# A change to a kernel

A Trainium2 kernel in raw Bass. Each change is traced through the code before it is run; then its result is given, and at the end why.

## The inputs

From the reference program:

~~~python
D_MODEL = 1024
BATCH = 1
SEQ = 256
DEPTH = 2
CHUNK = 64
PLE_DIM = 256
N_A = DEPTH // 2
N_B = DEPTH - N_A
POOL_WINDOWS = (2, 4, 8, 16)
N_POOL_GROUPS = len(POOL_WINDOWS)
POOL_GROUP_DIM = D_MODEL // N_POOL_GROUPS
POOL_WMAX = max(POOL_WINDOWS)
SB_HEADS = 16
SB_HEAD_DIM = D_MODEL // SB_HEADS
SB_SCALE = SB_HEAD_DIM ** -0.5
Q_BLOCK = 128
EPS = 1e-6
MLA_HEADS = 8
MLA_NOPE = 64
MLA_ROPE = 32
MLA_V = 64
MLA_QK = MLA_NOPE + MLA_ROPE
MLA_Q_RANK = 256
MLA_KV_RANK = 128
ROPE_THETA = 10000.0
MOBA_HEADS = 8
MOBA_HEAD_DIM = 64
MOBA_W = MOBA_HEADS * MOBA_HEAD_DIM
MOBA_BLOCK = 256
MOBA_TOPK = 3
MOBA_Q_CHUNK = 16
S5_GROUP = 16
S5_GROUPS = D_MODEL // S5_GROUP
S5_STATE = 64
S5_CHUNK = 128
DT_MIN = 1e-3
DT_MAX = 1e-1
D_FF = 4 * D_MODEL
N_EVEN = (DEPTH + 1) // 2
N_ODD = DEPTH // 2
IN_SIZES = [MLA_Q_RANK, MLA_KV_RANK, MLA_ROPE, MOBA_W, MOBA_W, MOBA_W]
IN_COLS = sum(IN_SIZES)
IN_SPLITS = [int(v) for v in np.cumsum(IN_SIZES)[:-1]]
def setup_inputs(seed=0):
    out = dict(first_inputs(seed))
    for name, value in second_inputs(seed + 1).items():
        if name != "x":
            out[name + "_2"] = value
    return out
def setup_inputs(seed=0):
    import zlib
    import numpy as np
    out = dict(_drawn_inputs(seed))
    spreads = {}
    factors = {'a_norm': 2.715,
     'a_scale': 3.822,
     'kv_norm': 5.144,
     'k_norm': 8.0,
     'b_norm': 5.034,
     'b_q_norm': 8.0,
     'mix_norm_g_2': 6.69,
     'g_cq_2': 8.0,
     'g_ckv_2': 8.0,
     'g_qn_mla_2': 8.0,
     'g_kn_mla_2': 8.0,
     'g_qn_moba_2': 8.0,
     'g_kn_moba_2': 8.0,
     'lam_re_2': 64.0,
     'lam_im_2': 34.816,
     'log_dt_2': 39.88,
     'b_re_2': 46.808,
     'b_im_2': 50.288,
     'c_re_2': 48.664,
     'c_im_2': 51.8,
     'ffn_norm_g_2': 8.0}
    for name, (base, spread) in spreads.items():
        noise = np.random.default_rng([zlib.crc32(name.encode()), seed]).standard_normal(out[name].shape)
        drawn = base * np.exp(spread * noise) if base else spread * noise
        out[name] = __import__('jax').numpy.asarray(drawn.astype(out[name].dtype))
    for name, factor in factors.items():
        out[name] = (out[name] * factor).astype(out[name].dtype)
    return out
~~~

## The kernel

This version passes the check below. Parts that the changes do not touch are left out, as marked.

~~~python
from contextlib import ExitStack
import concourse.bass as bass
from concourse import mybir
F32 = mybir.dt.float32
BF16 = mybir.dt.bfloat16
F32R = mybir.dt.float32r
ALU = mybir.AluOpType
ACT = mybir.ActivationFunctionType
AX_X = mybir.AxisListType.X
P = 128
S, D = 256, 1024
NT = S // P
KC = D // P
EPS = 1e-6
WINDOWS = (2, 4, 8, 16)
RING = 2
PARTS = 3
BLK = 4096
NH = 16
HD = 64
MH, MQK, MNOPE, MROPE = 8, 96, 64, 32
G, GI, GP = 64, 16, 64
GH, GQ = 2, 32
L = 8
NC = S // L
FB = 8
FC = 8
NB = FC * 2 * 4 * GI
QS = (0, 2, 1, 3)
# ... lines 30 to 32 left out
UG_BLOCKS = (0, 2, 1, 3)
# ... lines 34 to 37 left out
PLE_STEPS = {2: 5, 4: 4, 6: 5}
HID_BANKS = (2, 2)
LATE_INPUTS = ("o1", "o2")
# ... lines 41 to 47 stand in the diff
            "d_skip": 8, "g_cq": 2, "g_ckv": 1, "k_norm": 1, "q_norm": 1, "qn_mla": 1, "kn_mla": 1,
            "qn_moba": 1, "kn_moba": 1}
# ... lines 50 to 74 left out
    half = MROPE // 2
# ... lines 76 to 87 left out
class Units:
    def __init__(self):
        self.at, self.bank, self.before, self.by, self.count = {}, [], [], [], []
        self.last, self.turn, self.banks, self.high = {}, 0, list(range(8)), {}
    def add(self, name, freed_by, bank=None):
        if freed_by == "av":
            self.high[name] = len(self.high) + 1
            freed_by = "v"
        if bank is None:
            bank = self.banks[self.turn % len(self.banks)]
            self.turn += 1
        q = len(self.bank)
        assert name not in self.at, name
        self.at[name] = q
        self.bank.append(bank)
        self.before.append(self.last.get(bank))
        self.by.append(freed_by)
        self.count.append(self.by.count(freed_by))
        self.last[bank] = q
    def done(self, name):
        return self.at[name] + 1
    def emptied(self, name):
        return self.count[self.at[name]]
    def freed_in_order(self, names):
        counts = sorted(self.count[self.at[name]] for name in names)
        for name, count in zip(names, counts):
            self.count[self.at[name]] = count
def gemm(u, stage, blocks, freed_by):
    for nb in range(blocks):
        for t in range(NT):
            u.add((stage, nb, t), freed_by)
def turned(u, stage, n=4):
    for k in range(n):
        u.add(("T", stage, k), "va"[k % 2])
def turned_in_two(u, stage, units=range(4)):
    for k in units:
        u.add(("T", stage, k), "av")
def rolled(u, stage, following, freed_by):
    for nb in range(2):
# ... lines 127 to 132 left out
def plan():
# ... lines 134 to 143 left out
    for nb in range(2):
# ... lines 145 to 162 left out
    def sums(c):
# ... lines 164 to 188 left out
    for nb in range(2):
# ... lines 190 to 206 left out
    u.banks, u.turn = [4, 5, 6, 7], 0
    u.add(("rmap", 0), "v", bank=0)
    for b in range(5):
        if b < 4:
            u.add(("ug", b), "v", bank=4 + b)
# ... lines 212 to 230 stand in the diff
def soft_plan(u):
    u.add(("wv", 0, 0), "a", bank=2)
    for k in range(2):
        u.add(("T", "qmla", k), "a", bank=4 + 2 * k)
# ... lines 235 to 257 left out
def mlp_plan(u, layer):
    for k in (2, 3):
        u.add(("T", ("ffn", layer), k), "av", bank=k - 2)
    u.banks, u.turn = [4, 5, 6, 7], 2
# ... lines 262 to 276 left out
    if layer == 0:
        for f in range(IN_MLP, FC):
            for half in range(GH):
                u.add(("taps", f, half), "v", bank=2 * (f - IN_MLP) + half)
        for f in range(TURNS_IN_MLP, FC):
# ... lines 282 to 287 stand in the diff
    out = []
    a_in, a_out, w_kv, b_in, b_out = w["a_w_in"][0], w["a_w_out"][0], w["w_kv"], w["b_w_in"][0], w["b_w_out"][0]
    def add(name, parts, reader):
        out.append((name, parts, reader))
    def two(name, a, base, unit):
        for nb in range(2):
# ... lines 294 to 301 left out
    for nb in range(2):
# ... lines 303 to 310 left out
    add("wk", [(0, cols(w_in, 928, 1440))], ("wk", 0, 1))
    add("wv", [(0, cols(w_in, 1440, 1952))], ("wv", 0, 1))
    two("w_o", w["w_o_2"][0], 0, "w_o")
# ... lines 314 to 320 stand in the diff
    for name, h in (("gate", 0), ("val", 1), ("gate", 1)):
        glu(name, h)
    mlp_loads(w, add, cols, 1)
# ... lines 324 to 332 left out
def program(nc, w, out):
# ... lines 334 to 336 left out
    slot = {name: n % RING for n, (name, _, _) in enumerate(blocks)}
    done = u.done
# ... lines 339 to 351 stand in the diff
    size = {name: 8 * 416 if name == "wc" else BLK for name in split_names}
    with ExitStack() as ctx:
        def sb(name, shape, dt=F32):
            return ctx.enter_context(nc.sbuf_tensor(name, shape, dt))
        def sem(name):
            return ctx.enter_context(nc.semaphore(name))
        bank_all = ctx.enter_context(nc.psum_tensor("bank", [P, 8 * 512], F32))
# ... lines 359 to 364 stand in the diff
        xg_at = nc.alloc_sbuf_tensor_at("xg_at", [P, 8 * S], F32, offset=nc.sbuf_base)
        hidT_hi = sb("hidT_hi", [P, 4, S], F32R)
        hidT_lo = sb("hidT_lo", [P, 4, S], F32R)
        sp_hi = nc.alloc_sbuf_tensor_at("sp_hi", [P, 4, 384], F32R, offset=nc.sbuf_base + 4 * 2048)
        work = sb("work", [P, 12288])
        sp_lo = nc.alloc_sbuf_tensor_at("sp_lo", [P, 4, 384], F32R, offset=nc.sbuf_base + 4 * 1536)
        aux = sb("aux", [P, 5504])
        ring = sb("ring", [P, RING, BLK])
        split_at = nc.sbuf_base
        whi = sb("whi", [P, PARTS, BLK // 2], F32R)
        wlo = sb("wlo", [P, PARTS, BLK // 2], F32R)
# ... lines 376 to 383 left out
        allneg = sb("allneg", [P, P])
# ... lines 385 to 406 left out
        block_landed = [[sem(f"block_landed{i}{half}") for half in "ab"] for i in range(RING)]
        (pe_done, act_emptied, dve_emptied, tables_landed, p_landed, pools_landed, vecs_landed,
# ... lines 409 to 413 left out
         act_step, dve_step, pool_step, out_stored) = (
            sem(n) for n in (
# ... lines 416 to 423 left out
        val_landed = [sem(f"val_landed{b}") for b in range(2)]
        toep_landed = [sem(f"toep_landed{s}") for s in range(4)]
        readout_stored, taps_stored = ([sem(f"{n}_stored{b}") for b in range(2)] for n in ("readout", "taps"))
        x_half_landed = [sem(f"x_half_landed{b}") for b in range(2)]
        piece_landed = [sem(f"piece_landed{kk}") for kk in range(4)]
        ident_landed, piece_high, piece_low = (sem(n) for n in ("ident_landed", "piece_high", "piece_low"))
        ple_landed, lam_landed = sem("ple_landed"), sem("lam_landed")
# ... lines 431 to 448 stand in the diff
            return vcols[0:rows, VEC_AT[name] + c:VEC_AT[name] + c + 1]
        def weights(name, k, n, at=0):
            return ring[:, slot[name], at:at + k * n].rearrange("p (k n) -> p k n", k=k)
        def tok(at, n=D):
            return work[:, at:at + NT * n].rearrange("p (t n) -> p t n", t=NT)
        def bank(name):
            return ps[u.bank[u.at[name]]]
# ... lines 456 to 458 left out
        ident, tneg = const("ident"), const("tneg")
# ... lines 460 to 498 left out
        spun, crossed, driven = (aux[:, 2240 + 1024 * n:3264 + 1024 * n].rearrange("p (r m c) -> p r m c", r=2, m=4)
                                 for n in range(3))
# ... lines 501 to 508 stand in the diff
        ybuf = work[:, 10240:12288].rearrange("p (c s) -> p c s", c=KC)
        block = ctx.enter_context(nc.Block())
        @block.sync
        def _(sp):
            def toep_in(part, pairs=(0, 1)):
# ... lines 514 to 520 stand in the diff
                for pair in pairs:
                    for s in range(4):
                        rows = bass.AP(tensor=w["scratch_taps"].tensor, ap=[[1024, GI], [64, L], [1, 512]],
                                       offset=((2 * part + pair) * P + 32 * s) * 1024 + 64)
                        if part or pair:
                            sp.wait_ge(toep_landed[s], 16 * (2 * part + pair))
                        sp.dma_start(spare[:, pair, toep_slot[part], 512 * s:512 * s + 512], rows)\
                            .then_inc(toep_landed[s], 16)
            first = blocks[0][1][0][1]
            sp.dma_start(x[:, :, 0:512], w["x"].rearrange("b (t p) n -> p (b t) n", p=P)[:, :, 0:512])\
                .then_inc(x_half_landed[0], 16)
            for kk in range(4):
                sp.dma_start(ring[:, 0, 512 * kk:512 * kk + 512], first[:, kk]).then_inc(piece_landed[kk], 16)
            sp.dma_start(x[:, :, 512:D], w["x"].rearrange("b (t p) n -> p (b t) n", p=P)[:, :, 512:D])\
# ... lines 535 to 544 stand in the diff
                if n == 0:
                    continue
                if name == "w_group":
                    ple_in(0)
                if name == ("k", 0):
# ... lines 550 to 555 stand in the diff
                    for t in range(NT):
                        for nb in range(2):
                            sp.wait_ge(dve_emptied, u.emptied(("acc", 0, 2 * t + nb)))
                            at = 64 * nb + 16 * t
                            sp.dma_start(xch[at:at + 16, :, :], x[:, t, 512 * nb:512 * nb + 256]).then_inc(x_chunked, 16)
                    sp.wait_ge(x_chunked, 16 * 8)
# ... lines 562 to 580 stand in the diff
                            for l in range(2):
                                sp.dma_start(p_tok[:, l], w["p"][l, 0].rearrange("(t p) n -> p t n", p=P))\
                                    .then_inc(p_landed, 16)
                    continue
                if n >= RING:
                    before, _, reader = blocks[n - RING]
                    if before in order:
                        sp.wait_ge(low_made, 2 * order[before] + 2)
                    else:
                        sp.wait_ge(pe_done, done(reader))
                if name[0] == "readout":
                    for b in range(2):
                        sp.wait_ge(readout_stored[b], 32 * (name[1] + 1))
                    for q, (at, src) in enumerate(parts):
                        if name[1] and q < 2:
                            sp.wait_ge(toep_landed[q], 64)
# ... lines 597 to 609 stand in the diff
                    dst = ring[0:rows, slot[name], at:at + cols]
                    if len(src.shape) > 2:
                        dst = dst.rearrange("p (k n) -> p k n", k=src.shape[1])
                    sp.dma_start(dst, src).then_inc(block_landed[slot[name]][0], 16)
            rows_out = out.rearrange("b (t p) n -> p (b t) n", p=P)
            for k, (t, c0, c1) in enumerate(OUT_PIECES):
                sp.wait_ge(dve_emptied, u.emptied(("acc", 1, k)))
                sp.dma_start(rows_out[:, t, c0:c1], x[:, t, c0:c1]).then_inc(out_stored, 16)
            sp.wait_ge(out_stored, 16 * len(OUT_PIECES))
        @block.tensor
        def _(pe):
            def begin(name):
                before = u.before[u.at[name]]
                if before is not None and u.by[before] == "a":
                    pe.wait_ge(act_emptied, u.count[before])
                elif before is not None:
                    pe.wait_ge(dve_emptied, u.count[before])
                return bank(name)
            def emptied(name):
                if u.by[u.at[name]] == "a":
                    pe.wait_ge(act_emptied, u.emptied(name))
                else:
                    pe.wait_ge(dve_emptied, u.emptied(name))
            def weights_here(name, first=False):
                pe.wait_ge(block_landed[slot[name]][0], landed[name, 0] - (16 if first else 0))
                if name[0] == "readout":
                    pe.wait_ge(block_landed[slot[name]][1], landed[name, 1] - (16 if first else 0))
            def turn(stage, src, units=range(4), width=P, chunks=8, ready=None):
                for k in units:
                    b = begin(("T", stage, k))
                    if ready:
                        ready(k)
                    for cc in range(2):
                        c = 2 * k + cc
                        if c < chunks:
                            for t in range(NT):
                                last = pe.transpose(b[0:width, cc * S + t * P:cc * S + t * P + P],
                                                    src[:, t, c * width:(c + 1) * width], ident)
                    last.then_inc(pe_done, 1)
            def three(bank_cols, parts, at, w_high, w_low, first, last):
                high, low = parts
                pe.matmul(bank_cols, high[:, at[0], at[1]], w_high, start=first, stop=False)
                pe.matmul(bank_cols, high[:, at[0], at[1]], w_low, start=False, stop=False)
                return pe.matmul(bank_cols, low[:, at[0], at[1]], w_high, start=False, stop=last)
# ... lines 654 to 660 stand in the diff
                    g = 2 * order[name] + half
                    w_high, w_low = part_views(g, 4, width)
                    if not pieces:
                        pe.wait_ge(low_made, g + 1)
                    late = half and nb == 0 and turned_by in LATE_INPUTS
                    for t, part, kks in ((0, 0, (0, 1)), (1, 0, (0, 1)), (0, 1, (2, 3)), (1, 1, (2, 3))) if late else (
                            (0, 1, range(4)), (1, 1, range(4))):
                        if half == 0:
                            banks[t] = begin((stage, nb, t))
                        for kk in kks:
                            k = 4 * half + kk
                            if pieces and t == 0:
                                pe.wait_ge(low_made if kk == 3 else piece_low, half + 1 if kk == 3 else 3 * half + kk + 1)
                            if turned_by == "o1" and nb == 0 and t == 0 and k % 2 == 0:
# ... lines 675 to 684 stand in the diff
                            last.then_inc(pe_done, 1)
                            if amid and t == 0:
                                amid()
                        elif half:
                            continue
                        elif t:
                            last.then_inc(first_used, 1)
                        elif first:
                            first()
                    if between and half == 0:
                        between()
            def x_has(stage):
                return lambda k: emptied((stage, k // 2, 1))
            def x_gated(before):
                return lambda k: pe.wait_ge(x_updated, before + (2 if k < 2 else 4))
# ... lines 700 to 712 left out
            for stage in ("u", "za"):
                for nb in range(2):
                    product(stage, nb, (stage, nb), turned_by="a" if stage == "u" else None, pieces=(stage, nb) == ("u", 0),
                            first=(lambda: turn("a", x, units=(2, 3), ready=x_landed)) if (stage, nb) == ("u", 0) else None)
# ... lines 717 to 1038 left out
            def constant_products(name, count, width):
                idle = begin(name)
                for _ in range(count):
                    pe.matmul(idle[0:width, 0:width], hT_hi[:, 0, 0:width], hT_hi[:, 1, 0:width], start=True, stop=True,
                              skip_group_check=True)
# ... lines 1044 to 1079 left out
            def tap_product(n):
                b = begin(("toep", n))
                part, half = n // 2, n % 2
                wt = [spare[:, pair, toep_slot[part], :].rearrange("p (s j m h o) -> p s j m h o", s=4, j=L, m=2, h=GH)
                      for pair in range(2)]
                for s in range(4):
                    for q in range(4):
                        rows = slice(32 * QS[q], 32 * QS[q] + 32)
# ... lines 1088 to 1091 left out
            def read_out(part, halves, quarters):
                wr = weights(("readout", part), 32, P)
                for s in range(4):
                    for r in range(2):
                        for half in halves:
                            rows = slice(GP * half, GP * half + GP)
                            for q in quarters:
                                to = slice(32 * QS[q], 32 * QS[q] + 32)
                                last = pe.matmul(bank(("state_out", 2 * part + half))[to, s * P:(s + 1) * P],
                                                 states[rows, 8 * (4 * part + q) + 4 * r + s, :], wr[rows, 8 * q + 4 * r + s, :],
                                                 start=False, stop=(r == 1), skip_group_check=True)
                            if s == 3 and r == 1 and q == 3:
# ... lines 1104 to 1145 stand in the diff
            steps_done = [0]
            def link(ins):
                steps_done[0] += 1
                ins.then_inc(act_step, 1)
                act.wait_ge(act_step, steps_done[0])
            def filled(name):
                act.wait_ge(pe_done, done(name))
                return bank(name)
            def copy_out(name, dst, src=None, scale=1.0, func=ACT.Copy):
                b = filled(name)
                act.activation(dst, b[:, :] if src is None else src, func, scale=scale).then_inc(act_emptied, 1)
            def turned_out(stage, pairs, units=(1, 3), width=P):
                for k in units:
# ... lines 1159 to 1168 left out
                    ins.then_inc(act_emptied, 1)
            def turned_high(stage, name, units=range(4)):
                for k in units:
# ... lines 1172 to 1174 left out
                    else:
                        for cc in range(2):
                            ins = act.activation(hT_hi[:, 2 * k + cc, :], b[:, cc * S:cc * S + S], ACT.Copy,
                                                 scale=gain(name, 2 * k + cc))
                    ins.then_inc(high_turned, 1)
# ... lines 1180 to 1191 stand in the diff
                        act.wait_ge(f2_done, reader_of[before][1] + 1)
                    else:
                        act.wait_ge(pe_done, done(reader_of[before]))
                if name[0] in gained:
                    for kk in range(4):
                        n = slice(512 * kk, 512 * kk + 512)
                        ins = act.activation(whi[at][:, n], ring[:, slot[name], cols][:, n], ACT.Copy,
# ... lines 1199 to 1205 stand in the diff
                    fill(g)
            def squares_of_x(m):
# ... lines 1208 to 1422 left out
            def hidden_high(layer, n):
                to = hid_parts(n)[0]
# ... lines 1425 to 1472 left out
            for t in range(NT):
                for nb in range(2):
                    act.wait_ge(dve_emptied, u.emptied(("acc", 0, 2 * t + nb)))
# ... lines 1476 to 1482 left out
            for n in (2, 3):
                l = 4 * UG_BLOCKS[n]
# ... lines 1485 to 1521 stand in the diff
                refill(("val", hh), 1)
                refill(("gate", hh), 0)
                if hh:
# ... lines 1525 to 1531 left out
        def _(dve):
            steps_done = [0]
            def link(ins):
                steps_done[0] += 1
                ins.then_inc(dve_step, 1)
                dve.wait_ge(dve_step, steps_done[0])
            def filled(name):
                dve.wait_ge(pe_done, done(name))
                return bank(name)
            def emptied(name):
                dve.wait_ge(act_emptied, u.emptied(name))
# ... lines 1543 to 1565 left out
            def fill(g):
                name, cols, at = half_of(g)
# ... lines 1568 to 1577 left out
            def refill(name, half):
                g = 2 * order[name] + half + PARTS
                if g < 2 * len(split_names):
                    fill(g)
            def refill_piece(name, half, kk):
                g = 2 * order[name] + half + PARTS
                _, _, at = half_of(g)
# ... lines 1585 to 2136 left out
            dve.wait_ge(regrouped_by_act, 2)
            for b in range(2):
                dve.wait_ge(taps_stored[b], 32)
# ... lines 2140 to 2158 stand in the diff
                refill(("gate", hh), 0)
                if hh:
                    turned_low(("ffn", 1), "ffn1", (0, 1))
# ... lines 2162 to 2167 left out
        def _(pool):
# ... lines 2169 to 2201 left out
            for f in range(FC):
# ... lines 2203 to 2208 left out
                if f >= 2:
                    pool.wait_ge(pe_done, done(("taps", f - 2, 1)))
# ... lines 2211 to 2213 left out
                if f:
                    pool.wait_ge(pe_done, done((("f1", 0, f), 0, 0)))
                to = readouts[f % 2].rearrange("p x (k o) -> p x k o", k=L + 1)
# ... lines 2217 to 2220 left out
                pool.tensor_tensor(to, ar, c.unsqueeze(2).broadcast_to([P, 8, L + 1, GI]), ALU.mult).then_inc(pool_step, 1)
# ... lines 2222 to 2225 left out
                pool.tensor_tensor(to, to, at, ALU.subtract).then_inc(readouts_made, 1)
                pool.wait_ge(readouts_made, f + 1)
                pool.dma_start(w["scratch_readout"][:, 1024 * f:1024 * f + 1024]
                               .rearrange("p (x n) -> p x n", x=8), readouts[f % 2][:, :, GI:GI + P])\
# ... lines 2230 to 2235 stand in the diff
    import numpy as np
    def both(re, im):
# ... lines 2238 to 2244 left out
    cols = np.zeros((4, 32, 2, FC, GH), np.float32)
# ... lines 2246 to 2277 left out
    for name, shape in (("readout", (P, 2 * BLK)), ("taps", (FC // 2, P, 1024))):
# ... lines 2279 to 2283 left out
~~~

## The check

Each version is built for the chip and then run in the instruction-level simulator with its race detector on. The run must end, and the outputs must be finite and agree with the reference within bounds. A version can fail by a data race, a semaphore race, a deadlock, NaN or inf, wrong values, a read of memory that it has not written, or a refusal by the build. The simulator fills memory that was never written with NaN and refuses most reads of bytes that still belong to an earlier tile.

## Change 1, to the kernel above

~~~diff
--- before.py
+++ after.py
@@ -41,7 +41,7 @@
 LATE_TURN = 1
 REACH = 144
 WARM, HOLD = 9, 5
-KEEP = (37, 12, 5)
+KEEP = (37, 12, 6)
 SPLIT = ("u", "za", "a_out", "gate0", "k", "v", "q", "zb", "b_out", "gate1", "wc", "wq", "wk", "wv", "w_o",
          "val", "gate", "f1", "f2")
 VEC_ROWS = {"a_norm": 8, "a_scale": 8, "kv_norm": 8, "b_norm": 8, "mix0": 8, "ffn0": 8, "mix1": 8, "ffn1": 8,
@@ -212,19 +212,26 @@
         if b >= 2:
             u.add(("inject", b - 2), "v", bank=2 + b)
     u.add(("inject", 3), "v", bank=7)
-    for part in range(2):
-        for n in (2 * part, 2 * part + 1):
-            u.add(("toep", n), "", bank=n)
-        for n in (2 * part, 2 * part + 1):
-            u.add(("state_out", n), "v" if n == 2 else "a", bank=n)
-    for b in range(4):
-        u.add(("state_outT", b), "a")
-    u.banks, u.turn = list(range(8)), 0
+    for n in (0, 1):
+        u.add(("toep", n), "", bank=n)
+    for n in (0, 1):
+        u.add(("state_out", n), "a", bank=n)
+    for n in (2, 3):
+        u.add(("toep", n), "", bank=n)
+    for b in (0, 1):
+        u.add(("state_outT", b), "a", bank=4 + b)
+    for n in (2, 3):
+        u.add(("state_out", n), "v" if n == 2 else "a", bank=n)
+    for b in (2, 3):
+        u.add(("state_outT", b), "a", bank=4 + b)
     for h in range(2):
-        gemm(u, ("val", h), 1, "v")
+        for t in range(NT):
+            u.add((("val", h), 0, t), "v", bank=2 * h + t)
         if h:
-            turned_in_two(u, ("ffn", 1), (0, 1))
-        gemm(u, ("gate", h), 1, "a")
+            for k in range(2):
+                u.add(("T", ("ffn", 1), k), "av", bank=6 + k)
+        for t in range(NT):
+            u.add((("gate", h), 0, t), "a", bank=t if h else 4 + t)
     u.freed_in_order([("T", ("ffn", 1), 0), ("T", ("ffn", 1), 1), (("val", 1), 0, 0), (("val", 1), 0, 1)])
     mlp_plan(u, 1)
     return u
@@ -282,6 +289,9 @@
             for k in range(2):
                 u.add(("wT", f, k), "a", bank=4 + 2 * ((f - TURNS_IN_MLP) % 2) + k)
     u.banks, u.turn = list(range(8)), 4
+def glu_rows(w, base, part, half):
+    rows = w["w_glu_2"][0][512 * half:512 * half + 512, base:base + 512]
+    return rows.rearrange("(q a r) n -> a r q n", q=KC // 2, a=2)[part]
 def loads(w):
     def cols(a, c0, c1):
         return a[:, c0:c1].rearrange("(k p) n -> p k n", p=P)
@@ -314,7 +324,7 @@
     mlp_loads(w, add, cols, 0)
     def glu(name, h):
         base = 512 * h + (D if name == "gate" else 0)
-        add((name, h), [(0, cols(w["w_glu_2"][0], base, base + 512))], ((name, h), 0, 1))
+        add((name, h), [(0, [glu_rows(w, base, part, b) for b in range(GH)]) for part in range(2)], ((name, h), 0, 1))
     for half in range(2):
         add(("readout", half), [(1024 * q, w["scratch_readout"][:, half * BLK + 1024 * q:half * BLK + 1024 * q + 1024])
                                 for q in range(4)], ("state_out", 2 * half + 1))
@@ -339,13 +349,17 @@
     split_names = [name for name, _, _ in blocks if name[0] in SPLIT or name in SPLIT]
     split_names.insert(split_names.index(("f2", 0, FB - 1)) + 1, ("val", 0))
     order = {name: n for n, name in enumerate(split_names)}
+    early_gate = 2 * order["val", 0] + 1
+    split_halves = [(name, half) for name in split_names for half in range(2)]
+    split_halves[early_gate:early_gate + 2] = split_halves[early_gate + 1], split_halves[early_gate]
+    at_half = {pair: g for g, pair in enumerate(split_halves)}
     landed, arrived = {}, [[0, 0] for _ in range(RING)]
     for name, parts, _ in blocks:
         counts = arrived[slot[name]]
         for half in range(2 if name in order or name[0] == "readout" else 1):
             if name == ("u", 0) and half == 0:
                 continue
-            counts[half] += 16 if name in order else 32 if name[0] == "readout" else 16 * len(parts)
+            counts[half] += 16 * len(parts) if name in order else 32 if name[0] == "readout" else 16 * len(parts)
             landed[name, half] = counts[half]
     reader_of = {name: reader for name, _, reader in blocks}
     reader_of["val", 0] = (("val", 0), 0, 1)
@@ -359,6 +373,7 @@
         ps = [bank_all[:, 512 * i:512 * i + 512] for i in range(8)]
         x = sb("x", [P, NT, D])
         h = sb("h", [P, NT, D])
+        hT_raw = nc.alloc_sbuf_tensor_at("hT_raw", [P, 2, KC * S], F32, offset=nc.sbuf_base)
         hT = sb("hT", [P, 2, KC, S], F32R)
         hT_hi, hT_lo = hT[:, 0], hT[:, 1]
         ple_rows = nc.alloc_sbuf_tensor_at("ple_rows", [P, 2, D], F32, offset=nc.sbuf_base)
@@ -431,18 +446,21 @@
         high_made, low_made, high_turned, inv_ready, gelu_high, relu_ready, first_used, exps_ready = (
             sem(n) for n in ("high_made", "low_made", "high_turned", "inv_ready", "gelu_high", "relu_ready",
                              "first_used", "exps_ready"))
-        regrouped_by_act, first_gelus = sem("regrouped_by_act"), sem("first_gelus")
+        regrouped_by_act = sem("regrouped_by_act")
         sp_high, sp_low = sem("sp_high"), sem("sp_low")
         abs_ready, oz_high, oz_ready = (sem(n) for n in ("abs_ready", "oz_high", "oz_ready"))
         hid_made, hid_high, hid_low = sem("hid_made"), sem("hid_high"), sem("hid_low")
         gained = {"k": "kv_norm", "v": "kv_norm", "q": "b_norm", "zb": "b_norm"}
         def half_of(g):
-            name = split_names[g // 2]
+            name, half = split_halves[g]
             n = size[name] // 2
-            return name, slice(n * (g % 2), n * (g % 2) + n), (slice(None), g % PARTS, slice(0, n))
+            return name, slice(n * half, n * half + n), (slice(None), g % PARTS, slice(0, n))
         def raw_rows(g):
             name, cols, _ = half_of(g)
-            return val_rows[:, g % 2, :] if name == ("val", 0) else ring[:, slot[name], cols]
+            return val_rows[split_halves[g][1]] if name == ("val", 0) else ring[:, slot[name], cols]
+        def split_rows(v, g):
+            early = split_halves[g] == (("val", 0), 0)
+            return v.rearrange("p (a n) -> p a n", a=2) if early else v
         def const(name):
             return cst[:, CONST_AT[name]:CONST_AT[name] + CONST_COLS[name]]
         def gain(name, c=0, rows=P):
@@ -501,8 +519,8 @@
         faded = pT[:, :, :, :].rearrange("p l k s -> p (l k s)").rearrange("p (r m c) -> p r m c", r=2, m=4)
         waves = h
         fades = sig[:, :, :].rearrange("p b (x c) -> p (b x) c", c=NC)
-        toep_slot = [(2 * order["val", 0] + part) % PARTS for part in range(2)]
-        val_rows = work[:, 4096:8192].rearrange("p (b n) -> p b n", b=2)
+        toep_slot = [at_half[("val", 0), part] % PARTS for part in range(2)]
+        val_rows = (hT_raw[:, :, KC * S // 2:], work[:, 6144:8192])
         rmap = row_scales[:, 0:NC]
         rrow = row_scales[:, NC:2 * NC].rearrange("p (t c) -> p t c", t=NT)
         yc = work[:, 0:2048].rearrange("p (f j n) -> p f j n", f=2, j=L)
@@ -514,7 +532,7 @@
                 if part == 0:
                     sp.wait_ge(f2_done, FB - 1)
                 else:
-                    sp.wait_ge(first_used, order["f2", 0, FB - 1] + 1)
+                    sp.wait_ge(pe_done, done(("acc", 0, 3)))
                 sp.wait_ge(zeros_stored, 64)
                 for b in range(2):
                     sp.wait_ge(taps_stored[b], 16 * (part + 1))
@@ -535,10 +553,19 @@
                 .then_inc(x_half_landed[1], 16)
             sp.dma_start(ring[:, 0, BLK // 2:BLK].rearrange("p (k n) -> p k n", k=KC // 2), first[:, KC // 2:KC])\
                 .then_inc(block_landed[0][1], 16)
-            def val_in(half):
-                sp.dma_start(val_rows[:, half, :].rearrange("p (k n) -> p k n", k=KC // 2),
-                             w["w_glu_2"][0][512 * half:512 * half + 512, 0:512].rearrange("(k p) n -> p k n", p=P))\
-                    .then_inc(val_landed[half], 16)
+            def early_val_in():
+                sp.wait_ge(pe_done, done((("f1", 0, FB - 1), 0, 1)))
+                for b in range(GH):
+                    rows = slice(GP * b, GP * b + GP)
+                    for a in range(2):
+                        sp.dma_start(val_rows[0][rows, a, :].rearrange("p (k n) -> p k n", k=2),
+                                     glu_rows(w, 0, 0, b)[:, 2 * a:2 * a + 2]).then_inc(val_landed[0], 16)
+            def late_val_in():
+                sp.wait_ge(pe_done, done(("inject", 1)))
+                for b in range(GH):
+                    rows = slice(GP * b, GP * b + GP)
+                    sp.dma_start(val_rows[1][rows].rearrange("p (k n) -> p k n", k=KC // 2), glu_rows(w, 0, 1, b))\
+                        .then_inc(val_landed[1], 16)
             def ple_in(l):
                 sp.dma_start(ple_rows[:, :, :], w["ple_w"][l].rearrange("(k p) n -> p k n", p=P)).then_inc(ple_landed, 16)
             for n, (name, parts, _) in enumerate(blocks):
@@ -550,6 +577,7 @@
                     sp.wait_ge(pe_done, done(("ple0", 1, 1)))
                     ple_in(1)
                 if name == ("readout", 1):
+                    early_val_in()
                     toep_in(0, (0,))
                     sp.wait_ge(injects_made, FC)
                     sp.wait_ge(readouts_made, FC)
@@ -562,19 +590,30 @@
                     toep_in(0, (1,))
                     toep_in(1)
                 if name in order:
-                    (_, src), = parts
-                    k, width = src.shape[1] // 2, src.shape[2]
+                    src = parts[0][1]
+                    k, width = (KC // 2, 512) if len(parts) == 2 else (src.shape[1] // 2, src.shape[2])
                     for half in range(2):
                         if n >= RING:
                             before, _, reader = blocks[n - RING]
                             if before in order:
                                 whole = size[before] != size[name] or half
-                                sp.wait_ge(low_made, 2 * order[before] + (2 if whole else 1))
+                                sp.wait_ge(low_made, at_half[before, 1 if whole else 0] + 1)
                             else:
                                 sp.wait_ge(pe_done, done(reader))
+                        if name == ("gate", 0):
+                            at_read = slot["readout", 1]
+                            sp.wait_ge(block_landed[at_read][half], landed[("readout", 1), half])
                         dst = ring[:, slot[name], half * k * width:(half + 1) * k * width]
-                        sp.dma_start(dst.rearrange("p (k n) -> p k n", k=k), src[:, half * k:(half + 1) * k])\
-                            .then_inc(block_landed[slot[name]][half], 16)
+                        dst = dst.rearrange("p (k n) -> p k n", k=k)
+                        if len(parts) == 2:
+                            for b in range(GH):
+                                sp.dma_start(dst[GP * b:GP * b + GP], parts[half][1][b])\
+                                    .then_inc(block_landed[slot[name]][half], 16)
+                        else:
+                            sp.dma_start(dst, src[:, half * k:(half + 1) * k]).then_inc(block_landed[slot[name]][half], 16)
+                        if name == ("gate", 0) and half == 0:
+                            late_val_in()
+                            sp.wait_ge(block_landed[slot[name]][0], landed[name, 0])
                         if n == 2 and half == 0:
                             sp.dma_start(cst[:, P:], w["tables"][:, P:]).then_inc(tables_landed, 16)
                             sp.dma_start(aux[:, 2048:2048 + NPOOL], w["pools"]).then_inc(pools_landed, 16)
@@ -597,13 +636,6 @@
                         elif q >= 2:
                             sp.wait_ge(block_landed[slot[name]][q % 2], landed[name, q % 2] - 16)
                         sp.dma_start(ring[:, slot[name], at:at + 1024], src).then_inc(block_landed[slot[name]][q % 2], 16)
-                        if name[1] and q == 1:
-                            sp.wait_ge(pe_done, done(("inject", 3)))
-                            sp.wait_ge(toep_landed[3], 64)
-                            val_in(0)
-                    if name[1]:
-                        sp.wait_ge(val_landed[0], 16)
-                        val_in(1)
                     continue
                 for at, src in parts:
                     rows, cols = src.shape[0], src.shape[1] * (src.shape[2] if len(src.shape) > 2 else 1)
@@ -654,7 +686,7 @@
             def part_views(g, k, width):
                 _, _, at = half_of(g)
                 return (v[at].rearrange("p (k n) -> p k n", n=width) for v in (whi, wlo))
-            def product(stage, nb, name, width=512, turned_by=None, gelus=False, between=None, first=None, pieces=False,
+            def product(stage, nb, name, width=512, turned_by=None, between=None, first=None, pieces=False,
                         amid=None):
                 banks = {}
                 for half in range(2):
@@ -675,10 +707,6 @@
                                 pe.wait_ge(oz_ready, k // 2 + 1)
                             elif turned_by and nb == 0 and t == 0 and k % 2 == 0:
                                 emptied(("T", turned_by, k // 2))
-                            if gelus and t == 0 and k % 2 == 0:
-                                pe.wait_ge(gelu_ready, k // 2 + 2 if k else 1)
-                            if gelus and t == 0 and k == 1:
-                                pe.wait_ge(gelu_ready, 2)
                             last = three(banks[t][:, 0:width], (hT_hi, hT_lo), (k, slice(t * P, t * P + P)),
                                          w_high[:, kk, :], w_low[:, kk, :], k == 0, k == KC - 1)
                         if half and part:
@@ -1104,42 +1132,71 @@
                                 last.then_inc(pe_done, 1)
             def state_turn(n):
                 b = begin(("state_outT", n))
-                half = n // 2
-                for part in range(2):
+                part = n // 2
+                for half in range(GH):
                     emptied(("state_out", 2 * part + half))
                 for jj in range(4):
-                    last = pe.transpose(b[:, jj * P:(jj + 1) * P], yc[:, half, 4 * (n % 2) + jj, :], ident)
+                    last = pe.transpose(b[:, jj * P:(jj + 1) * P], yc[:, part, 4 * (n % 2) + jj, :], ident)
                 last.then_inc(pe_done, 1)
             def keep_busy(count):
                 emptied(("inject", 1))
                 for _ in range(count):
                     pe.matmul(bank(("inject", 0))[:, :], hT_hi[:, 0, 0:P], hT_hi[:, 0:2, :].rearrange("p c s -> p (c s)"),
                               start=True, stop=True, skip_group_check=True)
-            for part in range(2):
+            def tap_products(part):
                 for s in range(4):
                     pe.wait_ge(toep_landed[s], 32 * (part + 1))
                 for half in range(GH):
                     tap_product(2 * part + half)
-                if part == 0:
-                    weights_here(("readout", 0))
-                    keep_busy(KEEP[1])
-                    pe.wait_ge(states_ready, 1)
-                    for half in range(GH):
-                        read_out(0, (half,), range(4))
-                else:
-                    keep_busy(KEEP[2])
-                    pe.wait_ge(states_ready, 2)
-                    weights_here(("readout", 1), first=True)
-                    read_out(1, (0, 1), (0, 1))
-                    pe.wait_ge(states_ready, 3)
-                    weights_here(("readout", 1))
-                    read_out(1, (0, 1), (2, 3))
-            for n in range(4):
+            tap_products(0)
+            weights_here(("readout", 0))
+            keep_busy(KEEP[1])
+            pe.wait_ge(states_ready, 1)
+            for half in range(GH):
+                read_out(0, (half,), range(4))
+            tap_products(1)
+            for n in (0, 1):
                 state_turn(n)
-            for hh in range(2):
-                for name in ("val", "gate"):
-                    product((name, hh), 0, (name, hh), gelus=(name, hh) == ("val", 0), between=(
-                        lambda: turn(("ffn", 1), x, units=(0, 1), ready=x_gated(8))) if (name, hh) == ("gate", 1) else None)
+            emptied(("inject", 3))
+            for _ in range(KEEP[2]):
+                pe.matmul(bank(("inject", 2))[:, 0:P], allneg[:, :], allneg[:, :], start=True, stop=True,
+                          skip_group_check=True)
+            pe.wait_ge(states_ready, 2)
+            weights_here(("readout", 1), first=True)
+            read_out(1, (0, 1), (0, 1))
+            pe.wait_ge(states_ready, 3)
+            weights_here(("readout", 1))
+            read_out(1, (0, 1), (2, 3))
+            sums = {}
+            def glu_half(name, half, amid=None):
+                g = at_half[(name, 0), half]
+                w_high, w_low = part_views(g, 4, 512)
+                pe.wait_ge(low_made, g + 1)
+                for t in range(NT):
+                    if half == 0:
+                        sums[name, t] = begin(((name, 0), 0, t))
+                    for kk in range(4):
+                        k = 4 * half + kk
+                        if name == "val" and t == 0 and k % 2 == 0:
+                            pe.wait_ge(gelu_ready, k // 2 + 1)
+                        last = three(sums[name, t][:, :], (hT_hi, hT_lo), (k, slice(t * P, t * P + P)), w_high[:, kk, :],
+                                     w_low[:, kk, :], k == 0, k == KC - 1)
+                    if half:
+                        last.then_inc(pe_done, 1)
+                    elif t:
+                        last.then_inc(first_used, 1)
+                    elif amid:
+                        amid()
+            def second_turns():
+                for n in (2, 3):
+                    state_turn(n)
+            glu_half("val", 0, second_turns)
+            glu_half("gate", 0)
+            glu_half("val", 1)
+            glu_half("gate", 1)
+            for name in ("val", "gate"):
+                product((name, 1), 0, (name, 1), between=(
+                    lambda: turn(("ffn", 1), x, units=(0, 1), ready=x_gated(8))) if name == "gate" else None)
             mlp(1, x_gated(8))
         @block.scalar
         def _(act):
@@ -1180,12 +1237,14 @@
             def fill(g):
                 name, cols, at = half_of(g)
                 if name == ("val", 0):
-                    act.wait_ge(val_landed[g % 2], 16)
-                    act.wait_ge(pe_done, done(("toep", 2 * (g % 2) + 1)))
+                    part = split_halves[g][1]
+                    act.wait_ge(val_landed[part], 32 if part else 64)
+                    act.wait_ge(pe_done, done(("toep", 2 * part + 1)))
                 else:
-                    act.wait_ge(block_landed[slot[name]][g % 2], landed[name, g % 2])
+                    half = split_halves[g][1]
+                    act.wait_ge(block_landed[slot[name]][half], landed[name, half])
                 if g >= PARTS:
-                    before, second = split_names[(g - PARTS) // 2], (g - PARTS) % 2
+                    before, second = split_halves[g - PARTS]
                     if not second:
                         act.wait_ge(first_used, order[before] + 1)
                     elif reader_of[before][0] == "f2":
@@ -1199,7 +1258,7 @@
                                              scale=gain(gained[name[0]], 4 * (g % 2) + kk))
                     ins.then_inc(high_made, 1)
                     return
-                act.activation(whi[at], raw_rows(g), ACT.Copy).then_inc(high_made, 1)
+                act.activation(split_rows(whi[at], g), raw_rows(g), ACT.Copy).then_inc(high_made, 1)
             def refill(name, half):
                 g = 2 * order[name] + half + PARTS
                 if g < 2 * len(split_names):
@@ -1485,37 +1544,29 @@
                 act.activation(xg[:, l:l + 4], xch.rearrange("p j (l i) -> p j l i", i=GI)[:, ::-1, l:l + 4]
                                .rearrange("p j l i -> p l i j"), ACT.Copy).then_inc(regrouped_by_act, 1)
             act.preload_act_table_set("gelu_apprx_tanh_and_others")
-            for n in (0, 1, 3):
-                if n == 3:
-                    refill(("f2", 0, FB - 2), 1)
+            def state_out(n):
                 b = filled(("state_out", n))
                 part, half = n // 2, n % 2
-                dst = yc[:, half, :, 64 * part:64 * part + 64].rearrange("p j (g o) -> p j g o", g=4)
+                dst = yc[:, part, :, 64 * half:64 * half + 64].rearrange("p j (g o) -> p j g o", g=4)
                 act.activation(dst, b[:, :].rearrange("p (g j o) -> p j g o", g=4, j=L), ACT.Copy).then_inc(act_emptied, 1)
-            for n in range(4):
-                b = filled(("state_outT", n))
-                half = n // 2
-                yv = ybuf[:, 4 * half:4 * half + 4, :].rearrange("p q (c k) -> p k q c", k=L)[:, 4 * (n % 2):4 * (n % 2) + 4]
-                from_bank = b[:, :].rearrange("p (k q c) -> p k q c", k=4, q=4)
-                if n == 0:
-                    act.activation(yv[:, :, 0:2], from_bank[:, :, 0:2], ACT.Gelu_apprx_tanh)
-                    late = (yv, from_bank)
-                    continue
-                if n == 1:
-                    act.activation(yv[:, :, 0:2], from_bank[:, :, 0:2], ACT.Gelu_apprx_tanh).then_inc(first_gelus, 1)
-                    act.wait_ge(first_gelus, 1)
-                    act.activation(hT_hi[:, 1, :], ybuf[:, 1, :], ACT.Copy).then_inc(gelu_high, 1)
-                    for to, src in (late, (yv, from_bank)):
-                        act.activation(to[:, :, 2:4], src[:, :, 2:4], ACT.Gelu_apprx_tanh).then_inc(act_emptied, 1)
-                else:
-                    act.activation(yv, from_bank, ACT.Gelu_apprx_tanh).then_inc(act_emptied, 1)
-                if n % 2:
-                    act.wait_ge(act_emptied, u.emptied(("state_outT", n)))
-                    for c in (4 * half, 4 * half + 2):
-                        if c:
-                            act.activation(hT_hi[:, c:c + 2, :], ybuf[:, c:c + 2, :], ACT.Copy).then_inc(gelu_high, 1)
-                if n == 1:
-                    refill(("f2", 0, FB - 1), 0)
+            def gelus(part):
+                for n in (2 * part, 2 * part + 1):
+                    b = filled(("state_outT", n))
+                    yv = ybuf[:, 4 * part:4 * part + 4, :].rearrange("p q (c k) -> p k q c", k=L)[:, 4 * (n % 2):4 * (n % 2) + 4]
+                    act.activation(yv, b[:, :].rearrange("p (k q c) -> p k q c", k=4, q=4), ACT.Gelu_apprx_tanh)\
+                        .then_inc(act_emptied, 1)
+                act.wait_ge(act_emptied, u.emptied(("state_outT", 2 * part + 1)))
+                if part:
+                    act.wait_ge(low_made, at_half[("val", 0), 0] + 1)
+                for c in (4 * part, 4 * part + 2):
+                    act.activation(hT_hi[:, c:c + 2, :], ybuf[:, c:c + 2, :], ACT.Copy).then_inc(gelu_high, 1)
+            refill(("f2", 0, FB - 2), 1)
+            for n in (0, 1):
+                state_out(n)
+            gelus(0)
+            refill(("f2", 0, FB - 1), 0)
+            state_out(3)
+            gelus(1)
             refill(("f2", 0, FB - 1), 1)
             for hh in range(2):
                 refill(("val", hh), 0)
@@ -2140,19 +2191,18 @@
             dve.memset(states[:, :, 0:1], 0.0)
             for pair in range(2):
                 spin_pair(pair)
-            refill(("f2", 0, FB - 2), 1)
+            def gelus_low(part):
+                for n in (2 * part, 2 * part + 1):
+                    c = slice(2 * n, 2 * n + 2)
+                    dve.wait_ge(gelu_high, n + 1)
+                    dve.tensor_tensor(hT_lo[:, c, :], ybuf[:, c, :], hT_hi[:, c, :], ALU.subtract).then_inc(gelu_ready, 1)
+            gelus_low(0)
             b = filled(("state_out", 2))
-            dve.tensor_copy(yc[:, 0, :, 64:128].rearrange("p j (g o) -> p j g o", g=4),
+            dve.tensor_copy(yc[:, 1, :, 0:64].rearrange("p j (g o) -> p j g o", g=4),
                             b[:, :].rearrange("p (g j o) -> p j g o", g=4, j=L)).then_inc(dve_emptied, 1)
-            dve.wait_ge(first_gelus, 1)
-            link(dve.tensor_copy(hT_hi[:, 0, :], ybuf[:, 0, :]))
-            dve.tensor_tensor(hT_lo[:, 0, :], ybuf[:, 0, :], hT_hi[:, 0, :], ALU.subtract).then_inc(gelu_ready, 1)
-            for n in range(4):
-                if n == 2:
-                    refill(("f2", 0, FB - 1), 0)
-                c = slice(2 * n if n else 1, 2 * n + 2)
-                dve.wait_ge(gelu_high, n + 1)
-                dve.tensor_tensor(hT_lo[:, c, :], ybuf[:, c, :], hT_hi[:, c, :], ALU.subtract).then_inc(gelu_ready, 1)
+            dve.wait_ge(low_made, at_half[("val", 0), 0] + 1)
+            refill(("f2", 0, FB - 1), 0)
+            gelus_low(1)
             refill(("f2", 0, FB - 1), 1)
             for hh in range(2):
                 refills(("val", hh))
@@ -2230,6 +2280,11 @@
                     .then_inc(readout_stored[f % 2], 16)
             root(4)
             store_taps(FC // 2 - 1)
+            g = at_half[("val", 0), 0]
+            _, _, at = half_of(g)
+            pool.wait_ge(high_made, g + 1)
+            pool.tensor_tensor(split_rows(wlo[at], g), raw_rows(g), split_rows(whi[at], g), ALU.subtract)\
+                .then_inc(low_made, 1)
 _INS = ["x", "p", "a_w_in", "a_w_group", "a_w_out", "w_kv", "b_w_in", "b_w_out", "ple_w", "ple_gate_w",
         "w_in_2", "w_uq_2", "w_ukv_2", "w_o_2", "w_glu_2", "w_ff1_2", "w_ff2_2"]
 def s5_layouts(inputs):
~~~

### Trace

1. The diff, in order.
 - `KEEP[2]` goes from 5 to 6.
 - `plan`: `state_outT` 0 and 1 move ahead of `state_out` 2 and 3; banks become explicit: `state_outT` 4..7, `val` 2h+t, `ffn` turns 6 and 7, `gate` 4+t, then t.
 - `glu_rows`, `glu`: the row order of the GLU weights; two parts per load.
 - `split_halves`, `at_half`, `landed`: swaps two half-blocks; GLU halves count 32.
 - `hT_raw`, `val_rows`, `split_rows`: the first early half lives in hT, the second in work[6144:8192].
 - sync: `early_val_in`, `late_val_in`, waits of `toep_in(1)`, `gate 0` loads.
 - tensor: interleaved `state_turn`, `glu_half`, new filler matmuls.
 - scalar, vector: `gelus(part)`, `gelus_low(part)`. Pool: one subtract.

2. Numbering of halves. Let `("f2",0,FB-1)` have order m, so `val 0` has m+1 and, by the loop over `("gate",0),("val",1),("gate",1)`, `gate 0` has m+2. `early_gate` = 2m+3. After the swap, 2m+2 = val half 0, 2m+3 = gate half 0, 2m+4 = val half 1, 2m+5 = gate half 1. Tensor uses them in exactly that order: `glu_half("val",0)`, `("gate",0)`, `("val",1)`, `("gate",1)`. Slots mod 3 reuse val half 0's for gate half 1, and `fill(2m+5)` waits `first_used` for val 0. `fill(2m+6)` waits `first_used` ≥ m+3, raised by gate half 0. `fill(2m+7)` has predecessor (val 0, half 1) and waits `pe_done` of val. Each wait names the true predecessor.

3. Does `pe_done` still count in plan order? Plan: toep 0,1; state_out 0,1; toep 2,3; T0,T1; state_out 2,3; T2,T3; val 0; gate 0; val 1; ffn turns; gate 1. Tensor: `tap_products(0)`, `read_out(0,...)`, `tap_products(1)`, turns 0 and 1, then `read_out(1,...)`, whose increment needs `q == 3` and so comes only in the second call, half 0 then half 1. `second_turns` runs after t=0 of val half 0, where nothing is raised on `pe_done`. Val half 1 raises two, gate half 1 two. In val 1/gate 1 the turns run between halves. The orders agree.

4. `act_emptied`: plan order of "a" units is state_out 0,1, T0, T1, state_out 3, T2, T3, gate. Scalar runs `state_out(0)`, `state_out(1)`, `gelus(0)`, `state_out(3)`, `gelus(1)`. They agree. State_out 2 remains on the vector engine, ahead of the val units.

5. Banks. T0..T3 follow inject 0..3 (bank 2+b for b=2..5 gives 4..6, then 7). `begin` waits for each. Val 0 follows state_out 0,1; gate 0 follows T0,T1; val 1 follows state_out 2,3; ffn turns follow T2,T3; gate 1 follows val 0. The filler writes bank 6 after `emptied(("inject", 3))`, whose vector count follows inject 2's, and T2 comes later on the same queue. The filler reads `allneg`, an F32 tensor of its own, instead of hT. Its first write is in left-out code.

6. Does `keep_busy(KEEP[1])` race with scalar's earlier hT_hi writes? It reads chunks 0 and 1. Scalar writes them after T0 and T1, issued later on the tensor queue. The Trainium skill's tensor engine page says matmuls finish in program order, so `filled(("state_outT", 1))` covers it.

7. Raw bytes in hT. `hT_raw[:, :, 1024:]` is chunks 4..7 of both high and low. `early_val_in` waits for f1 FB-1, likely the last use of those chunks of the layer 0 hT. Later printed idle matmuls use chunks 0 and 1 only. `gelus(0)` and `gelus_low(0)` write chunks 0..3: disjoint. `gelus(1)` waits `low_made` ≥ 2m+3, and vector waits the same before chunks 4..7. Both raw readers, scalar and Pool, are finished by then. Left-out lines could use hT elsewhere; that is not visible.

8. Shapes: `val_rows[0][rows, a, :]` is 64×1024, viewed 64×2×512; the source `[:, 2a:2a+2]` is 64×2×512. Four DMAs give 64 on `val_landed[0]`, two give 32 on `val_landed[1]`; `fill` waits 64 and 32. `split_rows` gives whi and wlo [P,2,1024], matching the raw rows, with k = 2a + k'.

9. Channel order. Chunk 4·part+q, partition 64·half+r now holds channel 512·half+128q+64·part+r, since yc is indexed `[:, part, :, 64*half...]`. `glu_rows` takes 512·half + (q, a=part, r), put at partitions 64b+r, k=q. They match, for val and gate, both output halves.

10. Pool as second writer of `low_made`: can it raise out of turn? It waits `high_made` ≥ 2m+3. Scalar made that after `done(("toep", 1))`, and tensor, having finished f2 before the toep products, had waited for low index 2m+1. Vector's next, 2m+3, waits `low_made` ≥ 2m+3 itself. The count is ordered. All Pool operands are in SBUF, and Pool handles the same partitions elementwise.

11. Taps in the split buffers. Part 0 uses slot 2m+2, part 1 slot 2m+4, formerly f2 FB-1 half 1. Hence the stronger wait on `acc 0 3`, after all f2 products. `fill` waits toep 1 or toep 3 before overwriting. Gate half 0's slot is not a tap slot.

12. Deadlock? Gate 0's load waits state_out 1 and the readout 1 landing. `read_out(0)` needs neither. Scalar blocks in `refill(f2 FB-1, 0)` until gate lands, which needs only sync and tensor. Vector blocks on `state_out 2` after its spins; tensor reaches it with `states_ready` from earlier work. Tensor's T2,T3 need state_out 2 and 3 emptied: both engines get there. Val half 1 needs 2m+4, whose load `late_val_in` comes after gate half 0. No cycle.

13. Sync removals: `inject 3` and `toep_landed[3]` waits vanish with `val_in`. The new late load follows the gate wait on `done(("state_out",1))`, which is beyond inject 3 in `pe_done`. The loads of the value rows no longer wait for `toep_landed[3]` to reach 64; `fill` waits toep 1 or toep 3 itself. `block_landed` counts for gate are 32, raised by two DMAs and waited in full, as the Trainium skill's DMA page asks.

14. ybuf chunks 0..3 are now written before the last states. `ybuf` is work[10240:12288]; where `states` lives is left out, so an overlap cannot be shown.

15. Weighing: every printed count, bank and row order closes. The riskiest access is the raw val half in hT, closed by `act.wait_ge(low_made, at_half[("val", 0), 0] + 1)` and its vector twin. The remaining doubt is unseen users of hT and ybuf. The forecast is a pass.

Verdict before the run: it passes the check (chance of passing: 77 in 100).

### Result

The version passed the check. It also gave the right result on a Trainium2 chip.

## Why change 1 passed

A near version failed with a data race:

~~~text
RaceCondition: Single-core race (core 0)
WRITE(hT) without proper synchronization with prior op READ(hT) which is PE instruction #3545, but this WRITE is only synchronized with PE instructions through #3540.
Prior Instruction I-4617 :  PE Matmult out=[dt.float32@bank_set+3072:[[4096, 128], [1, 512]]] in=[dt.float32r@hT_set:[[4096, 128], [1, 512]], dt.float32r@hT_set:[[4096, 128], [1, 128]]] start_tensor_calc=True stop_tensor_calc=True tile_size=(128, 128) tile_position=(0, 0) 
[cut]
~~~

From that version to this one:

~~~diff
--- before.py
+++ after.py
@@ -42,5 +42,5 @@
 REACH = 144
 WARM, HOLD = 9, 5
-KEEP = (37, 12, 5)
+KEEP = (37, 12, 6)
 SPLIT = ("u", "za", "a_out", "gate0", "k", "v", "q", "zb", "b_out", "gate1", "wc", "wq", "wk", "wv", "w_o",
          "val", "gate", "f1", "f2")
@@ -1139,8 +1139,8 @@
                     last = pe.transpose(b[:, jj * P:(jj + 1) * P], yc[:, part, 4 * (n % 2) + jj, :], ident)
                 last.then_inc(pe_done, 1)
-            def keep_busy(count, n):
-                emptied(("inject", n + 1))
+            def keep_busy(count):
+                emptied(("inject", 1))
                 for _ in range(count):
-                    pe.matmul(bank(("inject", n))[:, :], hT_hi[:, 0, 0:P], hT_hi[:, 0:2, :].rearrange("p c s -> p (c s)"),
+                    pe.matmul(bank(("inject", 0))[:, :], hT_hi[:, 0, 0:P], hT_hi[:, 0:2, :].rearrange("p c s -> p (c s)"),
                               start=True, stop=True, skip_group_check=True)
             def tap_products(part):
@@ -1151,5 +1151,5 @@
             tap_products(0)
             weights_here(("readout", 0))
-            keep_busy(KEEP[1], 0)
+            keep_busy(KEEP[1])
             pe.wait_ge(states_ready, 1)
             for half in range(GH):
@@ -1158,5 +1158,8 @@
             for n in (0, 1):
                 state_turn(n)
-            keep_busy(KEEP[2], 2)
+            emptied(("inject", 3))
+            for _ in range(KEEP[2]):
+                pe.matmul(bank(("inject", 2))[:, 0:P], allneg[:, :], allneg[:, :], start=True, stop=True,
+                          skip_group_check=True)
             pe.wait_ge(states_ready, 2)
             weights_here(("readout", 1), first=True)
~~~

The place that could most easily break is the filler run after `state_turn(0)` and `state_turn(1)`. Moving those turns ahead of `read_out(1, ...)` lets scalar's `gelus(0)` start early. Of the tensor engine it needs nothing later than `filled(("state_outT", 1))`, then writes `hT_hi[:, c:c + 2, :]` for c = 0 and 2. Nothing after those turns on the tensor queue is covered by that wait.

The near version's `keep_busy(KEEP[2], 2)` stood exactly there and read `hT_hi[:, 0, 0:P]` and `hT_hi[:, 0:2, :]`. The message's output offset 3072 is 6 × 512, bank 6, which is `("inject", 2)`. Its 512 columns and two `hT_set` operands match that filler. The printed part of the message does not name the writer; among the printed writes of hT, the one that a wait on `("state_outT", 1)` releases and that overlaps this read is scalar's activation of chunks 0 and 1. It is synchronized through #3540, and the read is #3545.

The passing version fills with `allneg[:, :], allneg[:, :]`, so no tensor instruction reads those chunks between the turns and the GLU products. The remaining `keep_busy(KEEP[1])` precedes the turns in the queue; the Trainium skill's tensor engine page states that matmuls complete in program order, so the same wait covers it. Before the change both fillers preceded all `state_turn` calls, which protected them. The deciding rule, that a wait covers only tensor work up to its increment, comes from code and message.

The trace in hindsight. Steps 5 and 6 decided it together: step 5 recorded that the filler reads `allneg` "instead of hT", and step 6 closed the earlier filler through `filled(("state_outT", 1))`. Neither stated that an hT read in the later filler would race, and step 15 ranked the raw val half as riskiest instead.

Step 5 is false in "bank 2+b for b=2..5 gives 4..6": `range(5)` with `b >= 2` gives b = 2, 3, 4, hence banks 4, 5, 6; `inject 3` is added apart at bank 7. The bank conclusions stand.

Steps 5, 7 and 14 left doubts on left-out lines: the first write of `allneg`, other users of hT, and what overlaps `ybuf`. The pass in the simulator and the right result on the chip settle them for this version.

To carry over. When a consumer's work is moved earlier in a queue, check every filler matmul issued after the increment that releases the next writer: unless a wait orders the two, its operands must not overlap the part of a buffer (here the chunks of hT) which that writer overwrites.
